# A change to a kernel

A Trainium2 kernel in raw Bass. Each change is traced through the code before it is run; then its result is given, and at the end why.

## The inputs

From the reference program:

~~~python
D_MODEL = 1024
BATCH = 1
SEQ = 512
DEPTH = 1
H_A = 8
DQK_A = D_MODEL // 16
DV_A = D_MODEL // 8
QK_A = H_A * DQK_A
V_A = H_A * DV_A
CHUNK = 64
CONV_K = 4
H_B = 8
HD_B = D_MODEL // 8
W_B = H_B * HD_B
QBLK = 128
D_FF = 4 * D_MODEL
EPS = 1e-6
IN_SIZES = (QK_A, QK_A, V_A, V_A, H_A, H_A, W_B, W_B, W_B, D_MODEL, D_MODEL)
IN_COLS = sum(IN_SIZES)
N_MIXERS = 2
RMS_EPS = 1e-6
GN_EPS = 1e-6
NEG_INF = -1e30
NSA_HEADS = 16
NSA_HEAD_DIM = 64
NSA_KV_GROUPS = 4
NSA_Q_PER_GROUP = NSA_HEADS // NSA_KV_GROUPS
NSA_WIDTH = NSA_HEADS * NSA_HEAD_DIM
NSA_KV_WIDTH = NSA_KV_GROUPS * NSA_HEAD_DIM
CMP_BLOCK = 32
CMP_STRIDE = 16
CMP_HIDDEN = 256
SLC_BLOCK = 64
SLC_TOPN = 16
SLC_Q_BLOCK = 32
WIN_SIZE = 512
WIN_Q_BLOCK = 128
FORCED_SCORE = 1e3
NSA_PROJ = NSA_WIDTH + 6 * NSA_KV_WIDTH + 3 * NSA_HEADS + 3 * NSA_WIDTH
REL_BUCKETS = 32
REL_MAX_DIST = 128
RET_HEADS = 4
RET_QK_DIM = 256
RET_V_DIM = 512
RET_QK_WIDTH = RET_HEADS * RET_QK_DIM
RET_CHUNK = 128
def setup_inputs(seed=0):
    out = dict(first_inputs(seed))
    for name, value in second_inputs(seed + 1).items():
        if name != "x":
            out[name + "_2"] = value
    return out
def setup_inputs(seed=0):
    import zlib
    import numpy as np
    out = dict(_drawn_inputs(seed))
    spreads = {}
    factors = {'b_gate': 8.0, 'sb_q_norm_g': 3.121, 'sb_k_norm_g': 2.911, 'nsa_cmp_k_pos_2': 2.681}
    for name, (base, spread) in spreads.items():
        noise = np.random.default_rng([zlib.crc32(name.encode()), seed]).standard_normal(out[name].shape)
        drawn = base * np.exp(spread * noise) if base else spread * noise
        out[name] = __import__('jax').numpy.asarray(drawn.astype(out[name].dtype))
    for name, factor in factors.items():
        out[name] = (out[name] * factor).astype(out[name].dtype)
    return out
~~~

## The kernel

This version passes the check below. Parts that the changes do not touch are left out, as marked.

~~~python
from contextlib import ExitStack
import numpy as np
import concourse.bass as bass
from concourse import mybir
ALU = mybir.AluOpType
ACT = mybir.ActivationFunctionType
AX_X = mybir.AxisListType.X
F32 = mybir.dt.float32
F32R = mybir.dt.float32r
P = 128
S = 512
D = 1024
TB = S // P
KT = D // P
SLAB = 256
WIDE = 512
HALF_K = KT // 2
HALF_S = S // 2
M1, M2, M6, M5, M7, M3, M4 = range(7)
PRODUCTS = 7
EPS = 1e-6
# ... lines 22 to 37 left out
NQ, NKC, NVC, NKS, NVS, NKW, NVW, NG, NZ = 0, 1024, 1280, 1536, 1792, 2048, 2304, 2560, 2608
# ... lines 39 to 53 left out
    def add(kind, col0, n, w=SLAB):
# ... lines 55 to 106 left out
def program(nc, a, out):
    with ExitStack() as ctx:
# ... lines 109 to 112 left out
        def sb(name, shape, dt=F32, at=None):
            size = int(np.prod(shape[1:])) * 4
            if at is None:
                at = top[0]
                top[0] += -(-size // 32) * 32
                assert top[0] <= nc.sbuf_usable_end, (name, top[0])
            return nc.alloc_sbuf_tensor_at(name, shape, dt, offset=at)
        x_sb = sb("x_sb", [P, TB, D])
# ... lines 121 to 123 left out
        w_hi = [sb(f"w_hi{i}", [P, KT, SLAB], F32R) for i in range(2)]
        w_lo = [sb(f"w_lo{i}", [P, KT, SLAB], F32R) for i in range(2)]
# ... lines 126 to 128 left out
        xn = [sb(f"xn{b}", [P, D], at=arena + 2 * K16 + 4096 * b if b < 3
# ... lines 130 to 156 left out
        up_parts = [[sb(f"up{j}_{part}", [P, HALF_K, S], F32R, at=arena + K16 * j + 8192 * e)
                     for e, part in enumerate(("hi", "lo"))] for j in range(2)]
        up_raw = [sb(f"up_raw{j}", [P, HALF_K, S], at=arena + 2 * K16 + 8192 * j) for j in range(2)]
        down_raw = [sb(f"down_raw{i}", [P, HALF_K, WIDE], at=arena + 3 * K16 + 8192 * i) for i in range(4)]
        mix1 = sb("mix1", [P, HALF_K, HALF_S], at=arena + 5 * K16)
        mix2_parts = [sb(f"mix2_{part}", [P, HALF_K, HALF_S], F32R, at=arena + 5 * K16 + 4096 * (1 + e))
                      for e, part in enumerate(("hi", "lo"))]
        prod1 = sb("prod1", [P, 2, WIDE], at=arena + 5 * K16 + 12288)
        qn = sb("qn", [P, 8, S], at=arena)
        ks = sb("ks", [P, 2, S], at=arena + K16)
# ... lines 167 to 169 left out
        o_a = sb("o_a", [P, TB, D], at=arena + 2 * K16)
        o_b = sb("o_b", [P, TB, D], at=arena + 4 * K16)
# ... lines 172 to 188 left out
        y2 = sb("y2", [P, TB, D], at=arena)
        gain_bc = sb("gain_bc", [P, D], at=arena + K16)
        xo = sb("xo", [P, TB, D], at=arena + 3 * K16)
        cst = sb("cst", [P, C_ALL])
        vec = sb("vec", [P, V_ROWS])
        bif = sb("bif", [32 + HA, 1])
# ... lines 195 to 200 stand in the diff
        tile_t_at = top[0]
        tile_t = [sb(f"tile_t{i}", [P, S]) for i in range(2)]
        gates_n = sb("gates_n", [P, TB, 48])
        gate_f = sb("gate_f", [48, S], at=tile_t_at)
        m_bc = [sb("m_bc0", [P, S], at=tile_t_at + 2048), sb("m_bc1", [P, S], at=t1 + 7168 + 2048 * 3)]
        den_sum = sb("den_sum", [P, S - P], at=tile_t_at)
# ... lines 207 to 253 left out
        hi_done = sem("hi_done")
        lo_done = sem("lo_done")
# ... lines 256 to 264 left out
        var_ready = sem("var_ready")
        std_ready = sem("std_ready")
# ... lines 267 to 281 left out
        prod_added = sem("prod_added")
        first_added = sem("first_added")
# ... lines 284 to 357 left out
        W, NW = a["w_in_t"], a["nsa_w_in"]
        slabs = [(W, row0, col0, w, kind, i, half) for kind, row0, col0, w, i, half in mixer_slabs()]
        def add(kind, mat, col0, n, row0=0, w=SLAB):
            first = len(slabs)
# ... lines 362 to 364 left out
        def add_wide(kind, mat, col0, n, row0=0):
            first = len(slabs)
# ... lines 367 to 371 left out
        N_VA, N_IF, N_QA, N_QB, N_VB, N_OA, N_GA, N_GB = (
            mixer_kinds.index(kind) for kind in ("va", "if", "conv", "qb", "vb", "oa", "ga", "gb"))
        N_VA2 = N_QA + 4
        N_WO = add_wide("wo", a["w_out"], 0, 2)
# ... lines 376 to 380 left out
        N_NQ = add("nq", NW, NQ, 4)
# ... lines 382 to 400 left out
        tile_of, norm_tile_of, half_of, kinds = {}, {}, {}, []
# ... lines 402 to 434 left out
        tile_of[N_ALL] = len(kinds)
# ... lines 436 to 468 left out
        def wait_tile_free(eng, t):
            eng.wait_ge(free(t), turn_of[t] + 1)
# ... lines 471 to 473 left out
        def wait_slab_used(eng, n):
# ... lines 475 to 478 left out
            else:
                eng.wait_ge(tile_ready, tile_of[n + 1])
        DOWN_RAW = {M1: 0, M2: 1, M5: 2, M4: 1, M6: 0, M3: 3}
        def raw(n):
            if slabs[n][4] == "down" and slabs[n][5] != M7:
                return down_raw[DOWN_RAW[slabs[n][5]]]
            return w_raw[raw_of[n]]
        def wait_raw(act, n):
# ... lines 487 to 492 left out
            else:
                act.wait_ge(mixed_w, 4 * q + {M7: 1, M5: 2, M6: 3, M4: 4}[p])
        def slab_view(buf, n):
            if k_half(n) is None and slabs[n][4] != "down":
                return buf[:, :, 0:slabs[n][3]]
            return buf[:].rearrange("p k n -> p (k n)").rearrange("p (k n) -> p k n", n=WIDE)
        def split_hi(act, n):
# ... lines 500 to 504 left out
                wait_slab_used(act, n - 2)
            nc.scalar.activation(slab_view(w_hi[b], n), slab_view(raw(n), n), ACT.Copy).then_inc(hi_done, 1)
        def split_lo(dve, n):
            if n >= N_ALL:
                return
            b = n % 2
# ... lines 511 to 516 stand in the diff
            pe.wait_ge(lo_done, n + 1)
            wait_bank(pe, t)
            m = slice(i * P, (i + 1) * P)
            for k in ks:
                if activation_ready is not None and i == 0:
                    activation_ready(k)
                if kind in FEATURE:
                    o = bank(t)
                    three = ((w_hi[b][:, k, m], hi[:, k, :]), (w_hi[b][:, k, m], lo[:, k, :]),
                             (w_lo[b][:, k, m], hi[:, k, :]))
                else:
                    o = bank(t)[:, 0:w]
                    three = ((hi[:, k, m], w_hi[b][:, k, 0:w]), (hi[:, k, m], w_lo[b][:, k, 0:w]),
                             (lo[:, k, m], w_hi[b][:, k, 0:w]))
# ... lines 531 to 533 left out
            if ks[-1] == KT - 1:
                mm.then_inc(tile_ready, 1)
        def mm_half(pe, n, i, first_tile=None, hi=act_hi, lo=act_lo, activation_ready=None):
            t, b, k0 = tile_of[n] + i, n % 2, k_half(n) * HALF_K
            pe.wait_ge(lo_done, n + 1)
            if k_half(n) == 0:
                wait_bank(pe, t)
            m = slice(i * P, (i + 1) * P)
            wh, wl = slab_view(w_hi[b], n), slab_view(w_lo[b], n)
# ... lines 543 to 565 left out
        def feature_tiles(pe, n, src, block_ready, between=None, before=None, late=None, halves=False):
# ... lines 567 to 573 left out
            for j in range(TB - 1):
                block_ready(j)
                if j == 0 and before is not None:
                    wait_tile_free(pe, tile_of[before])
                    wait_tile_free(pe, tile_of[before] + 1)
# ... lines 579 to 612 left out
        def act_feature_tile(act, n, k, which, gain):
# ... lines 614 to 617 left out
            scale = 1.0 if gain is None else col(gain, k)
            nc.scalar.activation(act_hi[:, k, :], feature_bank(n, k), ACT.Copy,
                                 scale=scale).then_inc(ev_act if k < 2 else norm_hi, 1)
# ... lines 621 to 633 left out
        def act_evacuate(act, n, i):
# ... lines 635 to 638 left out
            cols = slice(s * slabs[n][3], (s + 1) * slabs[n][3])
# ... lines 640 to 646 left out
            if kind in ("va", "vb"):
                dst = v_a if kind == "va" else v_b
                scale = rstd[:, 0, i:i + 1] if n == N_VA + 1 else 1.0
                nc.scalar.activation(dst[:, i, cols], bank(t)[:, 0:slabs[n][3]], ACT.Copy,
                                     scale=scale).then_inc(done, 1)
# ... lines 652 to 654 left out
            elif kind in ("oa", "ga"):
                bias = 0.0 if kind == "oa" else half_bg[:, f:f + 1]
                nc.scalar.activation(ev_t[:, g, :], ps_g[:, g, :], ACT.Tanh, bias=bias,
                                     scale=0.5).then_inc(ev_act, 1)
# ... lines 659 to 663 left out
            elif kind == "up":
                nc.scalar.activation(ev_t[:, g, :], ps_g[:, g, :], ACT.Relu).then_inc(ev_act, 1)
                after_act(act, t, 1)
                j, k, cols = f // HALF_K, f % HALF_K, slice(0, HALF_S if f < HALF_K else S)
                nc.scalar.activation(up_raw[j][:, k, :], ev_t[:, g, :], ACT.Square).then_inc(ev_act, 1)
                after_act(act, t, 2)
                nc.scalar.copy(up_parts[j][0][:, k, cols], up_raw[j][:, k, cols]).then_inc(ev_act, 1)
# ... lines 671 to 689 left out
            elif kind == "ng":
                nc.scalar.activation(gate_f[:], ps_g[0:48, g, :], ACT.Tanh, scale=0.5).then_inc(done, 1)
            elif kind == "no":
                after_act(act, t, -1)
                nc.scalar.activation(ev_t[:, g, :], bank(t), ACT.Square,
                                     accum_out=ssq_y[:, i, s:s + 1]).then_inc(ev_act, 1)
# ... lines 696 to 701 left out
            elif kind == "nz":
                nc.scalar.activation(ev_t[:, g, 0:SLAB], ps_g[:, g, 0:SLAB], ACT.Tanh,
                                     scale=0.5).then_inc(ev_act, 1)
        def dve_evacuate(dve, order, n, i):
# ... lines 706 to 709 left out
            cols = slice(s * slabs[n][3], (s + 1) * slabs[n][3])
# ... lines 711 to 730 left out
            elif kind in ("oa", "ga"):
# ... lines 732 to 734 left out
                nc.vector.scalar_tensor_tensor(y_f[:, f, :], ev_t[:, g, :], 1.0, y_f[:, f, :],
                                               ALU.add, ALU.mult).then_inc(done, 1)
            elif kind == "gb":
# ... lines 738 to 742 left out
                nc.vector.tensor_tensor(y_lo[:, f, :], ev_t[:, g, :], y_hi[:, f, :].bitcast(F32),
                                        ALU.subtract).then_inc(done, 1)
            elif kind == "up":
                after_act(dve, t, 3)
                j, k, cols = f // HALF_K, f % HALF_K, slice(0, HALF_S if f < HALF_K else S)
                nc.vector.tensor_tensor(up_parts[j][1][:, k, cols], up_raw[j][:, k, cols],
                                        up_parts[j][0][:, k, cols].bitcast(F32), ALU.subtract).then_inc(done, 1)
            elif kind == "wo":
                tile_done(dve, t)
                tile_done(dve, t)
                nc.vector.tensor_tensor(x_sb[:, i, cols], x_sb[:, i, cols], ps, ALU.add)\
                    .then_inc(done, 1)
            elif kind == "nz":
                after_act(dve, t, 1)
                branch, c = s // 4, slice(s % 4 * SLAB, (s % 4 + 1) * SLAB)
                e = ev_t[:, g, 0:SLAB]
                order.link(nc.vector.scalar_tensor_tensor(e, e, 1.0, ps[:, 0:SLAB], ALU.add, ALU.mult))
                if branch == 0:
                    nc.vector.tensor_tensor(o_a[:, i, c], o_a[:, i, c], e, ALU.mult).then_inc(done, 1)
                else:
                    order.link(nc.vector.tensor_tensor(e, e, o_b[:, i, c], ALU.mult))
                    nc.vector.tensor_tensor(o_a[:, i, c], o_a[:, i, c], e, ALU.add).then_inc(done, 1)
            elif kind == "zw":
                after_act(dve, t, 1)
                e = ev_t[:, g, :]
                if s == 0:
                    order.link(nc.vector.scalar_tensor_tensor(e, e, 2.0, o_b[:, i, cols], ALU.mult, ALU.mult))
                else:
                    nc.vector.scalar_tensor_tensor(e[:, 0:256], e[:, 0:256], 2.0, o_b[:, i, 512:768],
                                                   ALU.mult, ALU.mult)
                    order.link(nc.vector.scalar_tensor_tensor(e[:, 256:512], e[:, 256:512], 2.0,
                                                              o_w[i // 2][:, i % 2, :], ALU.mult, ALU.mult))
                nc.vector.tensor_tensor(o_a[:, i, cols], o_a[:, i, cols], e, ALU.add).then_inc(done, 1)
            elif kind == "no":
                after_act(dve, t, 1)
                nc.vector.tensor_tensor(y2[:, i, cols], ps, gain_bc[:, cols], ALU.mult)\
                    .then_inc(done, 1)
        def dve_slab(dve, order, n):
            token_major = slabs[n][4] not in FEATURE and k_half(n) is None
            if not token_major:
                split_lo(dve, n + 1)
            if k_half(n) == 0:
                return
            for i in range(tiles_of(n)):
                dve_evacuate(dve, order, n, i)
                if i == 0 and token_major:
                    split_lo(dve, n + 1)
        def act_slab(act, n):
            split_hi(act, n + 1)
            if k_half(n) != 0:
                for i in range(tiles_of(n)):
                    act_evacuate(act, n, i)
        OUT_PARTS = [(slice(0, D),)] * (TB - 1) + [(slice(0, WIDE), slice(WIDE, D))]
# ... lines 796 to 820 stand in the diff
            r = rstd[:, which, j0:j1]
            order.link(nc.vector.reciprocal(r, r))
        def dve_normed(which, j):
            for c in ((slice(0, D),) if which == 0 or j < TB - 1 else (slice(0, D // 2), slice(D // 2, D))):
                nc.vector.tensor_scalar(xn[j][:, c], x_sb[:, j, c], rstd[:, which, j:j + 1], None,
                                        ALU.mult).then_inc(xn_ready, 1)
        def first_piece(buf, k):
            return slab_view(buf, N_VA)[:, k % HALF_K, :]
        def first_w_done(k, part):
            return (first_w_hi, hi_done)[k % HALF_K == HALF_K - 1] if part == 0 else \
                (first_w_lo, lo_done)[k % HALF_K == HALF_K - 1]
        def wait_first_w(eng, k, part):
            count = 3 * (k // HALF_K) + k % HALF_K + 1
            if k % HALF_K == HALF_K - 1:
                eng.wait_ge((hi_done, lo_done)[part], k // HALF_K + 1)
            elif part:
# ... lines 837 to 841 left out
        def wait_first_used(eng, k):
# ... lines 843 to 846 left out
            else:
                eng.wait_ge(tile_ready, tile_of[N_IF])
        def prod_count(q, p, i):
            return 2 * (PRODUCTS * q + p) + i + 1
        def added(q, p, i):
            return 2 * ((PRODUCTS - 1) * q + p - 1) + i + 1
        def wait_rows(eng, q, b):
            if b < 2:
                eng.wait_ge(first_added, 2 * q + b + 1)
            eng.wait_ge(prod_added, added(q, (M3, M4)[b // 2], b % 2))
        def down_operand(p):
# ... lines 858 to 860 left out
            half = slice(0, HALF_S) if p in (M1, M2, M3, M7) else slice(HALF_S, S)
# ... lines 862 to 876 left out
        def _(sp):
            def load_slab(n):
                mat, row0, col0, w, _, _, kh = slabs[n]
                b = raw_of[n]
                if raw_before[n] is not None:
                    sp.wait_ge(lo_done, raw_before[n] + 1)
# ... lines 883 to 894 left out
            def load_first(k):
                e, at = k // HALF_K, k % HALF_K * WIDE
                sp.dma_start(x_t[:, k, :], a["x_t"][k]).then_inc(first_in[k], 16)
                sp.dma_start(first_piece(w_raw[e], k), W[e, :, at:at + WIDE]).then_inc(first_in[k], 16)
            def load_x(b):
                sp.dma_start(x_sb[:, b, :], x_rows[:, b, :]).then_inc(x_in[b], 16)
# ... lines 901 to 920 left out
            def load_down(q, i):
                if q == 0:
                    sp.wait_ge(tile_ready, tile_of[N_MLP] - 2)
                else:
                    last_split = {0: M6, 1: M4, 2: M5, 3: M3}[i]
                    sp.wait_ge(lo_done, N_MLP + MLP_SLABS * (q - 1) + 4 + last_split + 1)
# ... lines 927 to 946 left out
            for n in range(N_NQ, N_ALL):
                if n == N_KC:
                    wait_tile_free(sp, tile_of[N_NQ] - 1)
# ... lines 950 to 966 left out
        def _(pe):
# ... lines 968 to 1030 left out
            for h in range(HA):
                n = N_QB + h
                if h == 0:
                    pe.wait_ge(u_col_ready, 1)
                    wait_tile_free(pe, tile_of[N_VA2 + 1])
                    wait_tile_free(pe, tile_of[N_VA2 + 1] + 1)
# ... lines 1037 to 1090 left out
            for h in range(HB):
                n = N_OA + h
                if h == 0:
                    wait_tile_free(pe, tile_of[N_VB + 3])
                    wait_tile_free(pe, tile_of[N_VB + 3] + 1)
# ... lines 1096 to 1133 left out
            feature_tiles(pe, N_MLP, lambda b: xn[b], lambda b: pe.wait_ge(xn_ready, b + 1),
                          before=N_MLP - 1, halves=True)
            def down_product(q, p):
                n = N_MLP + MLP_SLABS * q + 4 + p
                up0 = tile_of[n - p - 4]
                pe.wait_ge(lo_done, n + 1)
# ... lines 1140 to 1144 left out
                elif p in (M7, M3):
                    pe.wait_ge(mix_lo[2 if p == M7 else 3], q + 1)
                for i in range(2):
                    if p == M1 and q:
                        pe.wait_ge(prod_added, added(q - 1, M4, i))
                    elif p == M2 and q:
                        pe.wait_ge(prod_added, added(q - 1, M2, i))
                    elif p == M5 and q:
                        pe.wait_ge(prod_added, added(q - 1, M3, i))
                    elif p == M6:
                        pe.wait_ge(prod_copied, 2 * q + i + 1)
                    elif p == M7:
                        pe.wait_ge(prod_added, added(q, M6, i))
                    elif p == M3:
                        pe.wait_ge(prod_added, added(q, M5, i))
                    elif p == M4:
                        pe.wait_ge(prod_added, added(q, M7, i))
                    first = p in (M1, M2, M5)
# ... lines 1163 to 1177 left out
            def late_banks():
                pe.wait_ge(prod_added, added(3, M4, 1))
            pe.wait_ge(prod_added, added(3, M3, 1))
            feature_tiles(pe, N_NQ, lambda b: xn[b], lambda j: pe.wait_ge(xn_ready, TB + 1 + j + 1),
# ... lines 1182 to 1199 left out
            wait_tile_free(pe, tile_of[N_NG])
# ... lines 1201 to 1215 left out
            def cmp_scores(b):
                if b == 0:
                    pe.wait_ge(kvc_ready, 1)
                    wait_tile_free(pe, end_tile(N_NQ + 3) - 1)
                    wait_tile_free(pe, end_tile(N_NQ + 3) - 2)
# ... lines 1221 to 1237 left out
            def cmp_values(b):
# ... lines 1239 to 1243 left out
                for g in range(GN):
                    first, second = cmp_outputs(b)
# ... lines 1246 to 1343 left out
            feature_tiles(pe, N_NO, lambda b: o_a[:, b, :],
                          lambda b: wait_tile_free(pe, tile_of[N_NO - 1] + b), before=N_NO - 1)
# ... lines 1346 to 1348 left out
        def _(act):
# ... lines 1350 to 1353 left out
            def first_high(k):
                act.wait_ge(first_in[k], 32)
                nc.scalar.activation(act_hi[:, k, :], x_t[:, k, :], ACT.Copy, scale=col(V_MIX, k)).then_inc(first_hi, 1)
# ... lines 1357 to 1374 left out
            act.wait_ge(var_ready, 1)
            nc.scalar.activation(rstd[:, 0, :], ssq[:, 0, :], ACT.Sqrt).then_inc(std_ready, 1)
# ... lines 1377 to 1401 left out
            for n in range(N_IF, N_QB):
                if n > N_IF:
                    split_hi(act, n + 1)
                if n == N_QA:
                    wait_tile_free(act, tile_of[N_IF])
# ... lines 1407 to 1411 left out
                if n == N_VA2:
                    a_hi(0)
                    act.wait_ge(gate_dve, 1)
                    nc.scalar.activation(rows[1][:], rows[1][:], ACT.Exp, scale=-1.0).then_inc(gate_act, 1)
            def square(f):
# ... lines 1417 to 1419 left out
                wait_tile_free(act, tile_of[N_QB] + f)
                nc.scalar.activation(ev_t[:, f % 2, :], src, ACT.Square).then_inc(b_sq, 1)
            for h in range(HA):
# ... lines 1423 to 1442 left out
                nc.scalar.activation(num_sq[:], ps_t[:, 512:1024], ACT.Square).then_inc(a_num, 1)
# ... lines 1444 to 1449 left out
            nc.scalar.activation(den_sq[32:32 + HA, :], rows[2][:], ACT.Square, scale=EPS ** 0.5)\
                .then_inc(den_sq_done, 1)
            act.wait_ge(stat_sums, 3)
            nc.scalar.activation(stats[:], stats[:], ACT.Sqrt).then_inc(stat_roots, 1)
# ... lines 1454 to 1458 left out
            order.link(nc.scalar.activation(rstd[0:1, 3, 0:1], cst[0:1, C_ID:C_ID + 1], ACT.Exp))
# ... lines 1460 to 1462 left out
            for h in range(HB):
# ... lines 1464 to 1473 left out
                order.link(nc.scalar.activation(sp_t[:], sp_t[:], ACT.Exp, scale=-1.0))
# ... lines 1475 to 1479 left out
                for p, part in enumerate(SP_PARTS):
                    act.wait_ge(b_masked, 2 * h + p + 1)
                    nc.scalar.copy(sp_hi[:, part], sp_t[:, part]).then_inc(b_hi, 1)
                if h == 0:
                    split_hi(act, n + 1)
                act_evacuate(act, n, 0)
                act.wait_ge(b_min, h + 1)
                if h:
                    act.wait_ge(b_pv, h)
                nc.scalar.activation(attn_b[:], z, ACT.Exp).then_inc(b_attn, 1)
                act_evacuate(act, n, 1)
# ... lines 1491 to 1496 stand in the diff
            for k in range(KT):
                act_feature_tile(act, N_MLP, k, 1, V_MLP)
            def mixed_hi(q, s, ks):
                if s < 2:
                    act.wait_ge(mixed_up, 16 * q + 4 * (ks.stop - 1) + (1, 3)[s])
                else:
                    act.wait_ge(mixed_up, 16 * q + 16)
                    act.wait_ge(prod_done, prod_count(q, (M2, M1)[s - 2], 1))
                src, dst = MIXED[s]
                nc.scalar.copy(dst[0][:, ks, :], src[:, ks, :]).then_inc(mix_hi[s], 1)
            def copy_product(q, i):
                act.wait_ge(prod_done, prod_count(q, M1, i))
# ... lines 1509 to 1516 stand in the diff
                    j, i = f // 2, f % 2
                    if i == 0:
                        split_hi(act, n + j + 1)
                    if f == 0 and q:
                        act.wait_ge(mix_lo[3], q)
                    if f == 7:
                        split_hi(act, n + 5)
                    act_evacuate(act, n + j, i)
                    if f > HALF_K:
                        for s in (1, 0):
                            mixed_hi(q, s, slice(f - HALF_K - 1, f - HALF_K))
# ... lines 1528 to 1534 stand in the diff
                            mixed_hi(q, s, slice(HALF_K - 1, HALF_K))
                        copy_product(q, 1)
# ... lines 1537 to 1542 stand in the diff
            act_root(act, 2, 1)
            last_square(3)
            act_root(act, 2, 2)
            for k in range(KT):
                act_feature_tile(act, N_NQ, k, 2, V_PRE)
            def hidden(which):
                act.wait_ge(hid_mm, which + 1)
# ... lines 1550 to 1557 left out
            for n in range(N_NQ, N_KS + 1):
                split_hi(act, n + 1)
                if n == N_KC:
                    wait_tile_free(act, norm_tile_of[N_NQ] + 1)
# ... lines 1562 to 1577 left out
            def key_hi(c):
                keys, g = (ks, kw)[c // GN], c % GN
# ... lines 1580 to 1588 left out
            def exps(u):
                act.wait_ge(s_max, u + 1)
                for b in range(TB):
                    p = probs[u % 2][:, ROWS_AT[b]:ROWS_AT[b] + ROWS_W[b]]
                    ins = nc.scalar.activation(p, p, ACT.Exp, bias=rneg[:, u % 2, b:b + 1],
                                               accum_out=rsum[:, u % 2, b:b + 1])
# ... lines 1595 to 1645 left out
            for n in range(N_NO, N_ALL):
                split_hi(act, n + 1)
                for i in range(0 if k_half(n) == 0 else tiles_of(n)):
                    act_evacuate(act, n, i)
                    if n == N_ALL - 1:
                        act.wait_ge(var_ready, parts_before(3) + 1)
                        after_act(act, tile_of[n] + i, 1)
                        nc.scalar.activation(rstd[:, 3, i:i + 1], ssq_y[:, i, 1:2], ACT.Sqrt, scale=1.0 / D,
                                             bias=ssq[:, 3, i:i + 1]).then_inc(std_ready, 1)
        @block.vector
        def _(dve):
# ... lines 1657 to 1664 left out
            def first_low(k):
                e = k // HALF_K
                dve.wait_ge(first_hi, k + 1)
                nc.vector.scalar_tensor_tensor(act_lo[:, k, :], x_t[:, k, :], col(V_MIX, k),
                                               act_hi[:, k, :].bitcast(F32), ALU.mult,
                                               ALU.subtract).then_inc(first_lo, 1)
# ... lines 1671 to 1674 left out
            def scale_x(k):
                nc.vector.scalar_tensor_tensor(x_t[:, k, :], x_t[:, k, :], col(V_MIX, k), ps_t[:, 0:S], ALU.mult,
                                               ALU.mult).then_inc(scaled, 1)
            def scaled_low(k):
                dve.wait_ge(scaled_hi, k + 1)
                nc.vector.tensor_tensor(act_lo[:, k, :], x_t[:, k, :], act_hi[:, k, :].bitcast(F32),
                                        ALU.subtract).then_inc(scaled_lo, 1)
            dve.wait_ge(first_in[0], 32)
            nc.vector.tensor_copy(first_piece(w_hi[0], 0), first_piece(w_raw[0], 0)).then_inc(first_w0_hi, 1)
# ... lines 1684 to 1686 left out
            nc.vector.tensor_scalar(ssq[:, 0, :], ssq[:, 0, :], 1.0 / D, EPS, ALU.mult, ALU.add).then_inc(var_ready, 1)
            dve.wait_ge(std_ready, 1)
# ... lines 1689 to 1719 left out
            for n in range(N_IF, N_QB):
# ... lines 1721 to 1724 left out
                if n == N_QA:
                    wait_tile_free(dve, tile_of[N_IF])
# ... lines 1727 to 1737 left out
                if n == N_QA + 2:
                    nc.vector.tensor_tensor(rows[1][:], rows[2][:], rows[0][:], ALU.add).then_inc(gate_dve, 1)
                    nc.vector.tensor_scalar(rows[0][:], rows[0][:], -1.0, None, ALU.mult).then_inc(gate_dve, 1)
# ... lines 1741 to 1745 left out
            for h in range(HA):
# ... lines 1747 to 1749 left out
                nc.vector.scalar_tensor_tensor(decay[:], ps_z[:, 0:CAUSAL], DQK ** -0.5, decay[:], ALU.mult,
                                               ALU.mult).then_inc(a_probs, 1)
                if h < HA - 1:
                    a_lo(h + 1)
            def normalize(h):
                for e, (t, gain) in enumerate(((q_b, gq_s[:]), (k_b, col(V_KN, 0)))):
                    i = bc_load(h, e)
                    dve.wait_ge(bc_in[i % 8], 16 * (i // 8 + 1))
                    nc.vector.scalar_tensor_tensor(t[:, h, :], t[:, h, :], gain, bc[i % 8][:], ALU.mult,
                                                   ALU.mult).then_inc(b_normed, 1)
# ... lines 1760 to 1768 left out
            nc.vector.scalar_tensor_tensor(stats[32:32 + HA, :], ps_t[32:32 + HA, 1024:1536], 1.0 / P,
                                           den_sq[32:32 + HA, :], ALU.mult, ALU.add).then_inc(stat_sums, 1)
# ... lines 1771 to 1776 left out
            for h in range(HB):
# ... lines 1778 to 1784 left out
                for p, part in enumerate(SP_PARTS):
                    dve.wait_ge(b_hi, 2 * h + p + 1)
                    nc.vector.tensor_tensor(sp_lo[:, part], sp_t[:, part], sp_hi[:, part].bitcast(F32),
                                            ALU.subtract).then_inc(b_lo, 1)
# ... lines 1789 to 1819 left out
            def mix_up(q, k):
# ... lines 1821 to 1825 left out
                nc.vector.tensor_tensor(a21, a11, a21, ALU.subtract).then_inc(mixed_up, 1)
                dve.wait_ge(mixed_up, at + 2)
                nc.vector.tensor_tensor(a11, mix1[:, k, :], a11, ALU.subtract).then_inc(mixed_up, 1)
                dve.wait_ge(mixed_up, at + 3)
                nc.vector.tensor_tensor(a12, a12, a11, ALU.subtract).then_inc(mixed_up, 1)
            def mixed_lo(q, s, ks):
                src, dst = MIXED[s]
                dve.wait_ge(mix_hi[s], 4 * q + ks.stop if s < 2 else q + 1)
                nc.vector.tensor_tensor(dst[1][:, ks, :], src[:, ks, :], dst[0][:, ks, :].bitcast(F32),
                                        ALU.subtract).then_inc(mix_lo[s], 1)
            def mix_weights(q, which):
# ... lines 1837 to 1839 left out
                if which == 0:
                    for i in (3, 2):
                        dve.wait_ge(down_in[i], 16 * (q + 1))
                    dve.wait_ge(lo_done, n - 1)
                    out, first, op, second = t3, b22, ALU.subtract, b12
                elif which == 1:
                    dve.wait_ge(down_in[0], 16 * (q + 1))
                    out, first, op, second = b12, b12, ALU.subtract, b11
                elif which == 2:
                    dve.wait_ge(lo_done, n + M1 + 1)
                    out, first, op, second = b11, t3, ALU.add, b11
                else:
                    dve.wait_ge(lo_done, n + M2 + 1)
                    out, first, op, second = b21, b21, ALU.subtract, b11
                if which:
                    dve.wait_ge(mixed_w, 4 * q + which)
                nc.vector.tensor_tensor(out, first, second, op).then_inc(mixed_w, 1)
            def add_product(q, p, i):
                x = x_block(*{M1: (0, 0), M2: (0, 0), M6: (0, 1), M5: (1, 1), M7: (1, 1), M3: (0, 1),
                              M4: (1, 0)}[p], i)
                if p == M1:
                    dve.wait_ge(prod_copied, 2 * q + i + 1)
                    src = prod1[:, i, :]
                else:
                    dve.wait_ge(prod_done, prod_count(q, p, i))
                    src = down_bank(p, i)
                if p in (M1, M7, M3):
                    dve.wait_ge(prod_added, added(q, {M1: M2, M7: M5, M3: M6}[p], i))
                nc.vector.tensor_tensor(x, x, src, ALU.add).then_inc(first_added if p == M1 else prod_added, 1)
            for q in range(4):
                n = N_MLP + MLP_SLABS * q
                for f in range(8):
                    j, i = f // 2, f % 2
                    if i == 0:
                        split_lo(dve, n + j + 1)
# ... lines 1875 to 1878 left out
                    if f == 7:
                        mix_weights(q, 2)
                        split_lo(dve, n + 5)
# ... lines 1882 to 1884 left out
                    if f > HALF_K:
                        for s in (1, 0):
                            mixed_lo(q, s, slice(f - HALF_K - 1, f - HALF_K))
                for p in range(M2, PRODUCTS):
                    if p > M6:
                        for i in range(2):
                            add_product(q, p - 1, i)
# ... lines 1892 to 1898 stand in the diff
                        mix_weights(q, 3)
                    if p == M6:
                        for i in range(2):
                            add_product(q, M2, i)
                        mixed_lo(q, 2, slice(0, HALF_K))
                    elif p == M5:
                        mixed_lo(q, 3, slice(0, HALF_K))
# ... lines 1906 to 1925 stand in the diff
            dve.wait_ge(gates_mm, 1)
            nc.vector.tensor_scalar(gates_n[:], ps_t[:, 1024:1024 + TB * 48]
                                    .rearrange("p (b c) -> p b c", c=48), 1.0, 0.25, ALU.add,
                                    ALU.mult).then_inc(gates_ready, 1)
            split_lo(dve, N_KW + 1)
            dve.wait_ge(kvc_mm, 1)
            for e in range(2):
                half = slice(64 * e, 64 * e + 64)
# ... lines 1934 to 1940 left out
            def cmp_logits(b):
# ... lines 1942 to 1955 left out
                nc.vector.tensor_tensor(log, log, cmax[:].unsqueeze(2).broadcast_to([P, HN, NCMP]),
                                        ALU.subtract).then_inc(c_log, 1)
            def cmp_sums(b):
# ... lines 1959 to 1962 left out
                order.link(nc.vector.scalar_tensor_tensor(cs, cs, cst[:, C_VALID + b:C_VALID + b + 1],
                                                          gates_n[:, b, 0:HN], ALU.mult, ALU.mult))
# ... lines 1965 to 2036 left out
            nc.vector.tensor_scalar(ssq[:, 3, :], ssq_y[:, :, 0], 1.0 / D, EPS, ALU.mult, ALU.add)\
                .then_inc(var_ready, 1)
            for b in range(TB):
                dve_evacuate(dve, order, N_ALL - 1, b)
                r = rstd[:, 3, b:b + 1]
                dve.wait_ge(std_ready, parts_before(3) + b + 1)
                order.link(nc.vector.reciprocal(r, r))
                wait_tile_free(dve, tile_of[N_ALL - 1] + b)
                for c in OUT_PARTS[b]:
                    nc.vector.scalar_tensor_tensor(xo[:, b, c], y2[:, b, c], r, x_sb[:, b, c],
                                                   ALU.mult, ALU.add).then_inc(out_ready, 1)
        @block.gpsimd
        def _(pool):
# ... lines 2050 to 2099 left out
            def scale_y(h):
                i = 4 + h
                pool.wait_ge(bc_in[i % 8], 16 * (i // 8 + 1))
                nc.gpsimd.tensor_tensor(y_f[:, h, :], y_f[:, h, :], bc[i % 8][:], ALU.mult).then_inc(a_y, 1)
# ... lines 2104 to 2114 left out
                scale_y(h)
            for i in range(16, 20):
                load_bc(i)
            for h in range(HB):
                for p, blocks in enumerate(((0,), (1, 2, 3))):
                    pool.wait_ge(b_sp, 2 * h + p + 1)
                    mask_diagonals(sp_t, ALU.is_gt, blocks).then_inc(b_masked, 1)
# ... lines 2122 to 2127 stand in the diff
                if which:
                    pool.wait_ge(cmp_ready, 1)
                for k in range(16):
                    ins = nc.gpsimd.tensor_scalar(
                        cmp_in[which][:, k, :].rearrange("p (g c) -> p g c", c=NCMP),
                        pair[:, :, 2 * k:2 * k + CSTRIDE * (NCMP - 1) + 1:CSTRIDE], col(pos, k), None, ALU.add)
# ... lines 2134 to 2143 left out
            def q_lo(u):
# ... lines 2145 to 2147 left out
                nc.gpsimd.tensor_tensor(q_parts[u % 2][64 - half:128 - half, :],
                                        qn[half:half + 64, 4 * (h // 8) + h % 4, :],
                                        q_parts[u % 2][half:half + 64, :].bitcast(F32),
                                        ALU.subtract).then_inc(s_q, 1)
            def key_lo(c):
                keys, g = (ks, kw)[c // GN], c % GN
                half = 64 * (g % 2)
                pool.wait_ge(s_k_hi, c + 1)
                for to in (0, 64):
                    ins = nc.gpsimd.tensor_tensor(k_lo[c % 2][to:to + 64, :], keys[half:half + 64, g // 2, :],
                                                  k_hi[c % 2][half:half + 64, :].bitcast(F32), ALU.subtract)
# ... lines 2159 to 2218 left out
~~~

## The check

Each version is built for the chip and then run in the instruction-level simulator with its race detector on. The run must end, and the outputs must be finite and agree with the reference within bounds. A version can fail by a data race, a semaphore race, a deadlock, NaN or inf, wrong values, a read of memory that it has not written, or a refusal by the build. The simulator fills memory that was never written with NaN and refuses most reads of bytes that still belong to an earlier tile. The race detector takes semaphore waits and drains, with what follows from them, as order. Queue order serves between TensorE's matmuls and transposes, except in the row-tile case below; on another engine it does not order a compute instruction's write after an earlier compute instruction's read, whatever the distance. It also counts as data races, when nothing orders them, two engines on one PSUM bank and 32-partition quadrant, reads included; two matmuls from different row tiles of one tiling mode into one bank and quadrant; and two Pool instructions in which different Q7 cores both read or both write the same 16 partitions, the cores being counted from each operand's start partition. A wait on an engine's compute instruction covers its earlier compute instructions. Most reads of SBUF or PSUM bytes last written under another tensor's name are refused, padding included.

## Change 1, to the kernel above

~~~diff
--- before.py
+++ after.py
@@ -195,6 +195,7 @@
         ones_row = sb("ones_row", [HA, S], at=arena + 4 * K16 + 8192)
         u_col = sb("u_col", [P, TB, HA])
         ssq = sb("ssq", [P, 4, TB])
+        ssq_first = sb("ssq_first", [P, 2, TB])
         rstd = sb("rstd", [P, 4, TB])
         ssq_y = sb("ssq_y", [P, TB, 4])
         ev_t = sb("ev_t", [P, 2, S])
@@ -511,6 +512,15 @@
             dve.wait_ge(hi_done, n + 1)
             nc.vector.tensor_tensor(slab_view(w_lo[b], n), slab_view(raw(n), n),
                                     slab_view(w_hi[b], n).bitcast(F32), ALU.subtract).then_inc(lo_done, 1)
+        def split_lo_pool(pool, n):
+            b = n % 2
+            pool.wait_ge(hi_done, n + 1)
+            pool.wait_ge(lo_done, n)
+            for e in range(2):
+                ks = slice(e * HALF_K, (e + 1) * HALF_K)
+                ins = nc.gpsimd.tensor_tensor(w_lo[b][:, ks, :], raw(n)[:, ks, :], w_hi[b][:, ks, :].bitcast(F32),
+                                              ALU.subtract)
+            ins.then_inc(lo_done, 1)
         def mm_tile(pe, n, i, hi=act_hi, lo=act_lo, ks=range(KT), activation_ready=None):
             t, kind = tile_of[n] + i, slabs[n][4]
             b, w = n % 2, slabs[n][3]
@@ -796,25 +806,29 @@
         NORM_PARTS = (((0, 4),), ((0, 2), (2, 3), (3, 4)), ((0, 2), (2, 3), (3, 4)))
         def parts_before(which):
             return sum(len(parts) for parts in NORM_PARTS[:which])
-        def act_square(act, which, j, block_there):
+        def act_square(act, which, j, c, block_there):
             block_there(j)
-            ins = nc.scalar.activation(xn[j][:], x_sb[:, j, :], ACT.Square, accum_out=ssq[:, which, j:j + 1])
-            if j + 1 in [part[1] for part in NORM_PARTS[which]]:
+            cols = slice(c * WIDE, (c + 1) * WIDE)
+            first = j // 2 if which == 2 else 0
+            sums = ssq_first[:, which - 1, j:j + 1] if c == first else ssq[:, which, j:j + 1]
+            ins = nc.scalar.activation(xn[j][:, cols], x_sb[:, j, cols], ACT.Square, accum_out=sums)
+            if c != first and j + 1 in [part[1] for part in NORM_PARTS[which]]:
                 ins.then_inc(sq_done, 1)
         def act_root(act, which, p):
             j0, j1 = NORM_PARTS[which][p]
             act.wait_ge(var_ready, parts_before(which) + p + 1)
-            nc.scalar.activation(rstd[:, which, j0:j1], ssq[:, which, j0:j1], ACT.Sqrt).then_inc(std_ready, 1)
+            r = rstd[:, which, j0:j1]
+            nc.scalar.activation(r, r, ACT.Sqrt, scale=1.0 / D).then_inc(std_ready, 1)
         def act_rms(act, which, block_there):
             for p, (j0, j1) in enumerate(NORM_PARTS[which]):
                 for j in range(j0, j1):
-                    act_square(act, which, j, block_there)
+                    act_square(act, which, j, 1, block_there)
                 act_root(act, which, p)
         def dve_mean(dve, which, p):
             j0, j1 = NORM_PARTS[which][p]
             dve.wait_ge(sq_done, parts_before(which) + p + 1)
-            v = ssq[:, which, j0:j1]
-            nc.vector.tensor_scalar(v, v, 1.0 / D, EPS, ALU.mult, ALU.add).then_inc(var_ready, 1)
+            nc.vector.scalar_tensor_tensor(rstd[:, which, j0:j1], ssq_first[:, which - 1, j0:j1], EPS * D,
+                                           ssq[:, which, j0:j1], ALU.add, ALU.add).then_inc(var_ready, 1)
         def dve_inverse(dve, order, which, p):
             j0, j1 = NORM_PARTS[which][p]
             dve.wait_ge(std_ready, parts_before(which) + p + 1)
@@ -1491,6 +1505,9 @@
             sb_out(HB - 1)
             for n in range(N_GB, N_MLP):
                 act_slab(act, n)
+                if n == N_WO + 2:
+                    for b in range(TB):
+                        act_square(act, 1, b, 0, lambda b: wait_tile_free(act, tile_of[N_WO + 1] + b))
                 if n == N_GB + 3:
                     order.link(nc.scalar.activation(rstd[0:1, 3, 0:1], cst[0:1, C_ID:C_ID + 1], ACT.Sqrt))
             act_rms(act, 1, lambda b: wait_tile_free(act, tile_of[N_WO + 3] + b))
@@ -1509,8 +1526,11 @@
                 if q:
                     act.wait_ge(first_added, 2 * (q - 1) + i + 1)
                 nc.scalar.copy(prod1[:, i, :], down_bank(M1, i)).then_inc(prod_copied, 1)
+            def first_square(b):
+                act_square(act, 2, b, b // 2, lambda b: act.wait_ge(first_added, 2 * 3 + b + 1) if b < 2 else
+                           act.wait_ge(prod_added, added(3, M7, b - 2)))
             def last_square(b):
-                act_square(act, 2, b, lambda b: wait_rows(act, 3, b))
+                act_square(act, 2, b, 1 - b // 2, lambda b: wait_rows(act, 3, b))
             for q in range(4):
                 n = N_MLP + MLP_SLABS * q
                 for f in range(8):
@@ -1528,7 +1548,8 @@
                 copy_product(q, 0)
                 for p in range(M2, PRODUCTS):
                     if q == 3 and p == M4:
-                        last_square(0)
+                        for b in range(TB):
+                            first_square(b)
                     split_hi(act, n + 4 + p + 1)
                     if p == M2:
                         for s in (1, 0):
@@ -1537,6 +1558,7 @@
                     elif p == M6:
                         mixed_hi(q, 2, slice(0, HALF_K))
                         mixed_hi(q, 3, slice(0, HALF_K))
+            last_square(0)
             last_square(1)
             act_root(act, 2, 0)
             last_square(2)
@@ -1892,7 +1914,8 @@
                     if p == M7:
                         for i in range(2):
                             add_product(q, M1, i)
-                    split_lo(dve, n + 4 + p + 1)
+                    if n + 4 + p + 1 < N_NQ:
+                        split_lo(dve, n + 4 + p + 1)
                     if p == M2:
                         for s in (1, 0):
                             mixed_lo(q, s, slice(HALF_K - 1, HALF_K))
@@ -1906,20 +1929,21 @@
                 if q < 3:
                     for i in range(2):
                         add_product(q, M4, i)
+            add_product(3, M4, 0)
             dve_mean(dve, 2, 0)
-            add_product(3, M4, 0)
             dve_inverse(dve, order, 2, 0)
             dve_normed(2, 0)
-            add_product(3, M4, 1)
             dve_mean(dve, 2, 1)
             dve_normed(2, 1)
             dve_inverse(dve, order, 2, 1)
+            add_product(3, M4, 1)
             dve_normed(2, 2)
             dve_mean(dve, 2, 2)
             dve_inverse(dve, order, 2, 2)
             dve_normed(2, 3)
             for k in range(KT):
                 dve_feature_tile(dve, N_NQ, k, 2, V_PRE)
+            dve.wait_ge(lo_done, N_NQ + 1)
             for n in range(N_NQ, N_KS + 1):
                 split_lo(dve, n + 1)
             nc.vector.memset(hid_v[:, :, :, :, NCMP:CPAD], 0.0).then_inc(hid_pad, 1)
@@ -2122,6 +2146,7 @@
                 if h == 1:
                     for i in range(20, 24):
                         load_bc(i)
+            split_lo_pool(pool, N_NQ)
             for which, (pair, pos, n) in enumerate(((pairk, V_POSK, N_KC), (pairv, V_POSV, N_VC))):
                 wait_tile_free(pool, end_tile(n) - 2)
                 wait_tile_free(pool, end_tile(n) - 1)
~~~

### Trace

1. Hunks in order.
 - `ssq_first` [P, 2, TB] F32 is added, 32 bytes a partition.
 - `split_lo_pool` makes `w_lo[b]` on Pool and increments `lo_done`.
 - `act_square` takes a column half `c`. It writes half of `xn[j]`, sums into `ssq_first` or `ssq`, and gates `sq_done`.
 - `act_root` works in place on `rstd` with scale 1/D, and `dve_mean` writes `rstd`.
 - ACT squares columns 0 of the four blocks after slab N_WO+2.
 - `first_square` is added, `last_square` takes the other half, and `last_square(0)` moves behind the loop.
 - DVE skips `split_lo(N_NQ)`, moves the two M4 adds, and waits `lo_done` N_NQ+1.
 - Pool calls `split_lo_pool(pool, N_NQ)` before the cmp inputs.

2. Are the sums right? For which = 1, `first` is 0. The early pass has c = 0 and goes to `ssq_first[:, 0, j]`. `act_rms` has c = 1 and goes to `ssq[:, 1, j]`. For which = 2, `first` is j // 2. `first_square(b)` passes b // 2 and `last_square(b)` passes 1 - b // 2, so b = 0, 1 give halves 0 then 1, and b = 2, 3 give halves 1 then 0. Each column is squared once. `dve_mean` forms (first + EPS·D) + second, and the Sqrt of that times 1/D is the root of mean + EPS. The printed which = 0 code writes `ssq[:, 0, :]` and `rstd[:, 0, :]` by itself, so index which - 1 never sees 0 in the printed lines.

3. Does `sq_done` keep its count? It increments only where `c != first` and j+1 is in (2, 3, 4), so at j = 1, 2, 3, three per norm as before. An ACT increment covers earlier ACT instructions, so the `ssq_first` writes are covered too. `ssq_first` is written before `dve_mean` reads it, under that name.

4. `rstd` handoff: DVE writes, `var_ready`; ACT reads and writes the same bytes in one instruction, `std_ready`; DVE inverts after `dve.wait_ge(std_ready, ...)`. Each crossing has a wait. The dummy Sqrt touches only row 3.

5. Are the x columns final when `first_square` reads them? `add_product` maps M1 and M2 to block (0, 0), M6 and M3 to (0, 1), M5 and M7 to (1, 1), M4 to (1, 0). For b = 0 and 1 the waits are `first_added` 7 and 8, q = 3's M1 adds, and M1 itself waits for M2's. For b = 2 and 3 the waits are `added(3, M7, 0)` = 2·(18+3)+1 = 43, and 44; M7 waits for M5's. Those halves are final. The second halves wait through `wait_rows`: M3 is 45 and 46, M4 is 47 and 48. Adds still running write the other half, so the bytes are disjoint.

6. What of `xn` over `up_raw`? `xn[0..2]` start at arena + 2·K16, the bytes of `up_raw`. The printed last readers are `mixed_hi` on ACT and `mixed_lo` on DVE. DVE runs `mixed_lo(q, 2)` at M6 and `mixed_lo(q, 3)` at M5, each behind `mix_hi`. The M1 add comes at p == M7 and the M7 add at p == M3, both later on DVE. A wait on either covers those reads, and ACT's own reads follow through `mix_hi`. ACT's write is thus ordered without leaning on its queue. `xn[3]`'s address is in a left-out line, so it cannot be checked.

7. Early squares of norm 1: ACT runs `act_slab(act, N_WO + 2)`, which issues `split_hi(N_WO + 3)`, then waits for `tile_of[N_WO + 1] + b`. The wo adds of columns 0:512 increment `done` there. Can DVE reach them? `dve_slab(N_WO + 1)` first needs `hi_done` for N_WO+2, issued earlier by ACT. The next split needs N_WO+3, issued just before the squares. No cycle. The second pass writes columns 512:1024 of `xn`, disjoint from the first.

8. Those early writes come while PE still multiplies N_WO+2 and N_WO+3. If `xn` covered PE's wo operand this would be a race. That operand's address is left out. The old code already wrote `xn[0..2]` before the last tile was done; `xn[3]` alone came after all of it. Printed lines show no overlap; this remains the largest unknown.

9. DVE tail: add M4,0; mean 0; inverse 0; normed 0; mean 1; normed 1; inverse 1; add M4,1; normed 2; mean 2; inverse 2; normed 3. ACT: last 0, 1, root 0, last 2, root 1, last 3, root 2. Mean 0 needs last 1, which needs M3 adds, earlier on DVE. Mean 1 needs last 2, which needs 47, just issued. Inverse 1 needs root 1, which stands before last 3, so ACT does not need 48 yet. Last 3 gets 48 from add M4,1 before mean 2. No cycle.

10. Is `x_sb` ordered for `dve_normed`? Normed 2 reads block 2 after M4,0. The Trainium skill's Vector engine page says the per-op DRAIN does not make a same-engine read after write safe, so a wait or an explicit drain is needed: 47, then last 2, then `sq_done`, then mean 1 supplies it. Block 3 goes 48, last 3, mean 2. Normed 1 before inverse 1 is right, since part 0 covers blocks 0 and 1.

11. M4,1 is now read from PSUM later. PE's `late_banks` waits `added(3, M4, 1)`, so the bank guard moves with the add. DVE's steps before that add need no transpose from PE, so a late `late_banks` only delays.

12. `split_lo_pool(N_NQ)`: which DVE split vanished? q = 3, p = M4 = 6 asks for N_MLP + 3·MLP_SLABS + 11, which is N_NQ with eleven slabs per q. Only that one is skipped. Pool waits `hi_done` N_NQ+1 and `lo_done` N_NQ, then brings it to N_NQ+1. DVE waits for that count before N_NQ+1's split, so increments of the two engines are ordered and no wait has two ways to be met.

13. Memory of the Pool split: `split_hi` waits for slab N_NQ-2 to be used, so `hi_done` covers PE's reads of `w_lo[b]` as it did for DVE, whose split had no other wait. The raw DMA is behind ACT's read. Halves k 0:4 and 4:8 are disjoint, all start at partition 0, all in SBUF, so GpSimd may touch them. The increment on the second covers the first. Raw reload waits on `lo_done`, which now counts Pool.

14. Does Pool block anything? Its next printed work waits for tiles of N_KC, which come after N_NQ. ACT issues `split_hi(N_NQ)` at p == M4 after the first squares, whose waits (M1, M7 adds) need only products with slabs already split. DVE's new wait stands after the feature tiles, which use `xn` and not `w_lo`. It ends.

15. Space grows by 32 bytes; the total cannot be formed. Weighing: every printed order closes. The riskiest access is the early write of `xn`, closed for `up_raw` by the `first_added` and M7 waits, while for `xn[3]` and the wo operands the addresses are left out. If that failed, it would be a data race. The forecast is a pass.

Verdict before the run: it passes the check (chance of passing: 77 in 100).

### Result

The version passed the check. It also gave the right result on a Trainium2 chip.

## Why change 1 passed

A near version failed with a semaphore race:

~~~text
SemaphoreRace: Pool (I-12440) increments semaphore 130:lo_done from 81 to 82 and is not ordered after PE (I-4566)'s wait for it >= 81, which can be met by DVE (I-11130) (incremented it to 81) and also by this update: on hardware the wait may pass after either.
~~~

From that version to this one:

~~~diff
--- before.py
+++ after.py
@@ -516,4 +516,5 @@
             b = n % 2
             pool.wait_ge(hi_done, n + 1)
+            pool.wait_ge(lo_done, n)
             for e in range(2):
                 ks = slice(e * HALF_K, (e + 1) * HALF_K)
~~~

The easiest place to break was `lo_done`, a counter that, in the printed lines, only DVE incremented until this change. `split_lo_pool(pool, N_NQ)` adds Pool. The near version waited only on `pool.wait_ge(hi_done, n + 1)`. ACT's split of N_NQ is held back by the use of slab N_NQ-2, which says nothing about the low part of slab N_NQ-1.

The message fits: Pool moves `lo_done` from 81 to 82, so N_NQ is 81. PE's wait for 81 is `pe.wait_ge(lo_done, n + 1)` with n = 80, likely `down_product(3, M4)`. DVE's increment to 81 is likely the split of slab 80 at p == M3. Nothing ordered Pool's increment after that wait or after DVE's increment to 81. An early Pool increment could stand in for DVE's and let PE read an unfinished `w_lo`.

`pool.wait_ge(lo_done, n)` holds Pool until the count is 81, so its update can only make 82. On the other side, `dve.wait_ge(lo_done, N_NQ + 1)` keeps DVE's next split behind Pool's. The rule, from the message, is that a wait must not be reachable through different unordered increments. In the kernel before the change, the printed increments of `lo_done` all came from DVE's splits.

The trace in hindsight. The forecast was right. Step 12 decided it: it named the one DVE split that vanished, then closed both ends of the Pool increment, with the wait for N_NQ before it and DVE's wait for N_NQ+1 after it. The message's 81 and 82 agree with that count. Recounted, 43 to 48 in step 5 and the eleven slabs in step 12 also hold. Steps 6 and 8 rested on left-out addresses of `xn[3]` and the wo operands; the pass settles that doubt for the simulator, and the chip run gave the right result. Step 15 ranked the early `xn` write as riskiest, though the near version shows the semaphore handoff as the proven weak spot.

To carry over. When one increment of a counting semaphore moves to another engine, check that the new engine's increment is ordered after the earlier increments or after the waits that count them, as a wait for the previous count orders it, and that the old engine's next increment is ordered in the same way after the new engine's. A wait on the data's producer alone, such as `hi_done` here, does not order the counter when the producer is not itself ordered after those increments or waits.
